# A change to a kernel

A Trainium2 kernel in raw Bass. Each change is traced through the code before it is run; then its result is given, and at the end why.

## The inputs

From the reference program:

~~~python
D_MODEL = 1024
BATCH = 1
SEQ = 512
DEPTH = 2
CHUNK = 64
Q_BLOCK = 128
EPS = 1e-6
SSD_HEAD_DIM = 64
SSD_WIDTH = D_MODEL // 2
SSD_HEADS = SSD_WIDTH // SSD_HEAD_DIM
SSD_GROUPS = 2
SSD_STATE = 64
CONV_WIDTH = 4
XBC_WIDTH = SSD_WIDTH + 2 * SSD_GROUPS * SSD_STATE
POOL_WINDOWS = (2, 4, 8, 16)
POOL_GROUPS = len(POOL_WINDOWS)
POOL_WIDTH = D_MODEL // 4
POOL_GROUP_DIM = POOL_WIDTH // POOL_GROUPS
SB_HEAD_DIM = 64
SB_WIDTH = D_MODEL // 4
SB_HEADS = SB_WIDTH // SB_HEAD_DIM
MIX_WIDTH = SSD_WIDTH + POOL_WIDTH + SB_WIDTH
IN_WIDTH = SSD_WIDTH + XBC_WIDTH + SSD_HEADS + POOL_WIDTH + 3 * SB_WIDTH
PEER_HEADS = 8
PEER_TOPK = 16
N_KEYS = 128
N_EXPERTS = N_KEYS * N_KEYS
PEER_QDIM = 256
PEER_HALF = PEER_QDIM // 2
PEER_BLOCK = 128
kernel_name = "hybrid_ssd_pool_stickbreak_peer"
_drawn_inputs = setup_inputs
def setup_inputs(seed: int = 0):
    key = jax.random.key(seed)
    ks = jax.random.split(key, 22)
    L, D = DEPTH, D_MODEL
    f32 = jnp.float32
    nrm = jax.random.normal
    dt0 = jnp.exp(jax.random.uniform(ks[9], (L, SSD_HEADS), f32,
                                     float(np.log(1e-3)), float(np.log(1e-1))))
    return {
        'x': nrm(ks[0], (BATCH, SEQ, D), f32),
        'c': nrm(ks[1], (BATCH, D), f32),
        'ada_w': nrm(ks[2], (L, D, 6 * D), f32) * (0.5 * D ** -0.5),
        'ada_b': nrm(ks[3], (L, 6 * D), f32) * 0.01,
        'mix_norm_g': 1.0 + 0.05 * nrm(ks[4], (L, D), f32),
        'ffn_norm_g': 1.0 + 0.05 * nrm(ks[5], (L, D), f32),
        'w_in': nrm(ks[6], (L, D, IN_WIDTH), f32) * D ** -0.5,
        'conv_w': nrm(ks[7], (L, CONV_WIDTH, XBC_WIDTH), f32) * CONV_WIDTH ** -0.5,
        'conv_b': nrm(ks[8], (L, XBC_WIDTH), f32) * 0.01,
        'dt_bias': dt0 + jnp.log(-jnp.expm1(-dt0)),
        'a_log': jnp.log(jax.random.uniform(ks[10], (L, SSD_HEADS), f32, 1.0, 16.0)),
        'd_skip': 1.0 + 0.05 * nrm(ks[11], (L, SSD_HEADS), f32),
        'ssd_norm_g': 1.0 + 0.05 * nrm(ks[12], (L, SSD_WIDTH), f32),
        'pool_w': nrm(ks[13], (L, POOL_GROUPS, POOL_GROUP_DIM, POOL_GROUP_DIM), f32) * POOL_GROUP_DIM ** -0.5,
        'pool_scale': 1.0 + 0.1 * nrm(ks[14], (L, POOL_WIDTH), f32),
        'w_out': nrm(ks[15], (L, MIX_WIDTH, D), f32) * MIX_WIDTH ** -0.5,
        'peer_wq': nrm(ks[16], (L, D, PEER_HEADS * PEER_QDIM), f32) * D ** -0.5,
        'peer_keys': nrm(ks[17], (L, PEER_HEADS, 2, N_KEYS, PEER_HALF), f32) * PEER_HALF ** -0.5,
        'peer_u': nrm(ks[18], (L, N_EXPERTS, D), f32) * D ** -0.5,
        'peer_v': nrm(ks[19], (L, N_EXPERTS, D), f32),
        'final_norm_g': 1.0 + 0.05 * nrm(ks[20], (D,), f32),
    }
def setup_inputs(seed=0):
    import zlib
    import numpy as np
    out = dict(_drawn_inputs(seed))
    spreads = {}
    factors = {'conv_b': 3.489}
    for name, (base, spread) in spreads.items():
        noise = np.random.default_rng([zlib.crc32(name.encode()), seed]).standard_normal(out[name].shape)
        drawn = base * np.exp(spread * noise) if base else spread * noise
        out[name] = jnp.asarray(drawn.astype(out[name].dtype))
    for name, factor in factors.items():
        out[name] = (out[name] * factor).astype(out[name].dtype)
    return out
~~~

## The kernel

This version passes the check below. Parts that the changes do not touch are left out, as marked.

~~~python
from contextlib import ExitStack
import concourse.bass as bass
from concourse import mybir
F32 = mybir.dt.float32
F32R = mybir.dt.float32r
U32 = mybir.dt.uint32
ALU = mybir.AluOpType
ACT = mybir.ActivationFunctionType
AX = mybir.AxisListType
P = 128
LAYERS = 2
D = 1024
KT = D // P
T = 512
NT = T // P
EPS = 1e-6
HEADS = 8
# ... lines 18 to 25 left out
N_Q = 16
N_KEYS = 128
OUT0 = N_IN
WQ0 = OUT0 + N_OUT
U0 = WQ0 + N_Q
EV0 = U0 + N_KEYS
STREAM = EV0 + N_KEYS
# ... lines 33 to 36 left out
ADA_SETS = 3
ADA_COLS = 2 * D
ADA_GROUPS = ADA_COLS // T
ADA_SLOTS = 3
# ... lines 41 to 43 left out
assert sorted(FIRST_ADA) == list(range(KT))
SEGS = 16
PH = 8
# ... lines 47 to 68 stand in the diff
GATHER0 = 37
POOL_LO1 = U0 + GATHER0 + 2
def quads_of(n):
    if not GATE0 <= n < GATE1:
        return []
    i = n - GATE0
    first = i // 2 * 3 + i % 2
    return [q for q in ([first] if i % 2 == 0 else [first, first + 1]) if q < QUADS]
assert [q for n in range(N_KEYS) for q in quads_of(n)] == list(range(QUADS))
STORES = 4
# ... lines 79 to 100 stand in the diff
PCOL = {}
_c = 0
for _n, _w in PARAMS:
# ... lines 104 to 110 left out
assert [c for n in range(N_Q - 1) for c in chunks_of(n)] == list(range(GAP_ADA, ADA_CHUNKS))
# ... lines 112 to 119 left out
class Steps:
# ... lines 121 to 128 left out
    def link(self, ins):
        ins.then_inc(self.sem, 1)
        self.n += 1
        self.eng.wait_ge(self.sem, self.n)
def build(nc, xT, cT, final_g, adaw, wst, params, keysT, u_0, u_1, v_0, v_1, g_dram, a_dram, outT):
    u_rows, v_rows = (u_0, u_1), (v_0, v_1)
    ctx = ExitStack()
    with ctx:
        def sb(name, shape, dt=F32, where=ctx):
            return where.enter_context(nc.sbuf_tensor(name, shape, dt))
        def sem(name):
            return ctx.enter_context(nc.semaphore(name))
        ident = sb("ident", [P, P])
        tri_le = sb("tri_le", [P, P])
        neg_ge = sb("neg_ge", [P, P], F32R)
        tri_lt = sb("tri_lt", [P, P])
        ones = sb("ones", [P, P])
# ... lines 146 to 152 stand in the diff
        fin_g = sb("fin_g", [P, KT])
        par = sb("par", [P, NPAR])
        mod = sb("mod", [P, 6, KT])
        mod_raw = sb("mod_raw", [P, 6 * KT])
        gs = sb("gs", [P, 2, KT])
        over_h = ExitStack()
        vacc = sb("vacc", [P, D], where=over_h)
# ... lines 160 to 165 stand in the diff
        w_lo = [sb(f"w_lo{s}", [P, KT, P], F32R) for s in range(2)]
        tiny = sb("tiny", [P, 16, 32])
        ssd_g = tiny[:, 0, 16:20]
# ... lines 169 to 171 left out
        def ada_place(n):
            late = n - ADA_CHUNKS
            if ADA_SLOTS <= late < GAP_ADA:
                rows = 4 * (late - ADA_SLOTS)
# ... lines 176 to 180 left out
            if n < KT:
                rows = Z0 if n == 6 else Q0
# ... lines 183 to 198 left out
        h32 = sb("h32", [P, KT, T], where=mixer)
# ... lines 200 to 219 left out
        early = ExitStack()
# ... lines 221 to 251 left out
        router = ExitStack()
# ... lines 253 to 258 left out
        spread = sb("spread", [P, P], where=router)
        sb("r_idx", [P, 3 * TG - P], where=router)
        topv = sb("topv", [P, NT, SEGS, TOPK], where=router)
# ... lines 262 to 269 stand in the diff
        gcoef = sb("gcoef", [P, UG], where=router)
        router.close()
# ... lines 272 to 279 stand in the diff
        pick = sb("pick", [P, HK, TOPK], where=r2)
        route = sb("route", [P, 3, HK], where=r2)
        gsum = sb("gsum", [P, 2, PH], where=r2)
# ... lines 283 to 300 stand in the diff
        sb("to_rows", [P, 29728 - 29056], where=late)
        ada_row = [sb(f"ada_row{s}", [P, T], where=late) for s in range(2)]
# ... lines 303 to 310 left out
        banks = ctx.enter_context(nc.psum_tensor("banks", [P, 8, T], F32))
        bank = [banks[:, i, :] for i in range(8)]
# ... lines 313 to 325 left out
        s_adam = sem("modulation_done")
        s_modr = sem("next_modulation_taken")
# ... lines 328 to 330 left out
        s_wl = sem("w_lo_ready")
# ... lines 332 to 343 left out
        s_dve = sem("dve_steps")
# ... lines 345 to 407 left out
        s_shift = sem("gate_exponent_ready")
        s_gexp = sem("gate_exp_ready")
        s_rt = sem("route_ready")
        s_rtt = sem("route_transposed")
# ... lines 412 to 414 left out
        s_hsh = sem("gather_rhs_shifted")
        s_htr = sem("gather_rhs_transposed")
        s_htv = sem("gather_rhs_ready")
        s_gidx = sem("gather_rows_known")
        s_xtr = sem("extra_rows_spread")
        s_gidx2 = sem("extra_gather_rows_known")
        s_htr2 = sem("extra_gather_rhs_spread")
        s_g = [sem(f"gathered{s}") for s in range(RING)]
        s_gd = sem("gathered_used")
        s_ga = sem("gather_gelu_ready")
        s_gm = sem("gate_matrices_done")
        s_gv = sem("gate_matrices_taken")
        s_gst = [sem(f"gates_stored{s}") for s in range(2)]
# ... lines 428 to 430 left out
        s_cp = sem("coef_product_ready")
        s_chi = sem("coef_hi_ready")
# ... lines 433 to 511 left out
        def _(pool):
# ... lines 513 to 545 left out
            def lo(l, n):
                g = l * STREAM + n
                pool.wait_ge(s_tile, g - 1)
                pool.wait_ge(s_wh, g + 1)
                pool.tensor_tensor(w_lo[g % 2][:, :, :].rearrange("p a b -> p (a b)"), w_raw[:, g % RAWS, :],
                                   w_hi[g % 2][:, :, :].rearrange("p a b -> p (a b)").bitcast(F32),
                                   ALU.subtract).then_inc(s_wl, 1)
            def gather(l, k):
                n = l * GATHERS + k
                if n >= RING:
                    pool.wait_ge(s_gd, n - RING + 1)
                if k == HK:
                    pool.wait_ge(s_gidx2, l + 1)
                rows = u_rows[l] if k < UG else v_rows[l]
                pool.indirect_dma_start(
                    out=ring[:, n % RING, :], out_offset=None, in_=rows[:, :],
                    in_offset=bass.IndirectOffsetOnAxis(ap=gidx[:, k % UG:k % UG + 1], axis=0)
                ).then_inc(s_g[n % RING], 16)
            for l in range(LAYERS):
# ... lines 565 to 567 left out
                        load_ada(1, c)
                for n in range(POOL_LO0, POOL_LO1):
# ... lines 570 to 583 stand in the diff
            def hi(l, n):
                g = l * STREAM + n
# ... lines 586 to 590 left out
                nc.scalar.activation(w_hi[g % 2][:, :, :].rearrange("p a b -> p (a b)"), w_raw[:, g % RAWS, :],
                                     ACT.Copy).then_inc(s_wh, 1)
            def norm_square(k):
                nc.scalar.activation(h32[:, k, :], x[:, k, :], ACT.Square).then_inc(s_sq, 1)
# ... lines 595 to 615 left out
            for l in range(LAYERS):
# ... lines 617 to 744 left out
                for n in range(N_Q):
# ... lines 746 to 748 left out
                    nc.scalar.activation(qT[:, s, :], bank[s][:, :], ACT.Copy).then_inc(s_taken, 1)
# ... lines 750 to 755 left out
                for n in range(N_KEYS):
                    for q in quads_of(n):
                        act.wait_ge(s_oh, l * QUADS + q + 1)
                        for t in range(QUAD):
                            oh = oneh[q % OH_SLOTS][:, 1, t, :]
                            ins = nc.scalar.activation(oh, oh, ACT.Copy, scale=idxT[:, 2, q * QUAD + t:q * QUAD + t + 1])
                        ins.then_inc(s_gh, 1)
                    hi(l, U0 + n + 2)
                    p = n // 2
# ... lines 765 to 793 stand in the diff
                            bank[2 + q % 2][:, :].rearrange("p (t e) -> p t e", t=QUAD),
# ... lines 795 to 813 stand in the diff
            for k in range(KT):
# ... lines 815 to 818 left out
        def _(pe):
            mm = nc.tensor.matmul
            steps = Steps(pe, None, s_pset)
            def project(l, n, s, tokens=None):
                t = slice(0, T) if tokens is None else tokens
                pe.wait_ge(s_wh, l * STREAM + n + 1)
                pe.wait_ge(s_wl, l * STREAM + n + 1)
# ... lines 826 to 868 left out
            for l in range(LAYERS):
# ... lines 870 to 1188 left out
                def u_tile(n, s):
                    project(l, U0 + n, s, tokens=slice(TG, T))
                def route_rows(tt):
                    pe.wait_ge(s_rt, l * (NT - 1) + tt)
                    for a in range(3):
# ... lines 1194 to 1206 stand in the diff
                scores(N_Q - 1, 1)
                u_tile(1, 1)
# ... lines 1209 to 1212 left out
                    pe.wait_ge(s_arg, l * 4 + 4)
                pe.wait_ge(s_hsh, l + 1)
# ... lines 1215 to 1231 stand in the diff
                steps.settle()
                per = GATE_LOOP // 2 * 3
                def gate_tiles(i, tiles):
                    for j in range(tiles):
                        u_tile(i * GATE_LOOP + (GATE0 + j), j % 2)
                        for u in quads_of(GATE0 + j):
                            pe.wait_ge(s_oh, l * QUADS + u + 1 + i * per)
                            pe.wait_ge(s_gh, l * QUADS + u + 1 + i * per)
                            pe.wait_ge(s_gv, l * QUADS + u + 1 + i * per)
# ... lines 1241 to 1247 left out
                for n in range(GATE0 + loops * GATE_LOOP, GATE1):
                    u_tile(n, n % 2)
                    for u in quads_of(n):
                        pe.wait_ge(s_oh, l * QUADS + u + 1)
                        pe.wait_ge(s_gh, l * QUADS + u + 1)
                        pe.wait_ge(s_gv, l * QUADS + u + 1)
# ... lines 1254 to 1260 left out
                def v_block(b, j, first=False, final=False):
                    pe.wait_ge(s_wh, l * STREAM + b + (EV0 + 1))
                    pe.wait_ge(s_wl, l * STREAM + b + (EV0 + 1))
                    pe.wait_ge(s_coef, l * N_KEYS + b + 1)
                    for k in (2, 3, 4, 5, 6, 7, 0, 1) if first else range(KT):
# ... lines 1266 to 1272 stand in the diff
                                pe.wait_ge(s_gd, (l + 1) * GATHERS)
                            nc.tensor.transpose(bank[k][:, 0:P], vacc[:, k * P:(k + 1) * P], ident[:, :])
                            last = mm(bank[k][:, P:TG], vacc2[:, k * P:(k + 1) * P], token_of[:, :], start=True, stop=True)
                            if k < KT - 1:
# ... lines 1277 to 1284 stand in the diff
                    for j in range(GROUP):
                        v_block(g * GROUP + j, j)
# ... lines 1287 to 1291 left out
        def _(dve):
# ... lines 1293 to 1295 left out
            def lo(l, n):
                g = l * STREAM + n
                if g == LAYERS * STREAM:
                    return
                if g >= 2:
                    dve.wait_ge(s_tile, g - 1)
                dve.wait_ge(s_wh, g + 1)
                v.tensor_tensor(w_lo[g % 2][:, :, :].rearrange("p a b -> p (a b)"), w_raw[:, g % RAWS, :],
                                w_hi[g % 2][:, :, :].rearrange("p a b -> p (a b)").bitcast(F32),
                                ALU.subtract).then_inc(s_wl, 1)
# ... lines 1306 to 1312 left out
            def modulated(l, which):
# ... lines 1314 to 1319 left out
                for k in range(KT):
                    dve.wait_ge(s_hh, l * HI_PARTS + (which * (KT + 5) + k + 1))
                    v.scalar_tensor_tensor(hL[:, k, :], h32[:, k, :], mod[:, 3 * which, k:k + 1],
                                           hH[:, k, :].bitcast(F32), ALU.add, ALU.subtract).then_inc(s_rhs, 1)
# ... lines 1324 to 1326 left out
            for j, p0, w in ((0, 0, 2), (0, 64, 4), (1, 0, 8), (1, 64, 16)):
                ins = v.tensor_scalar(inv_count[p0:p0 + 64, j, :], inv_count[p0:p0 + 64, j, :], float(w), None, ALU.min)
            ins.then_inc(s_const, 1)
            dve.wait_ge(s_const, 12)
# ... lines 1331 to 1338 stand in the diff
            for l in range(LAYERS):
                dve.wait_ge(s_par, (l + 1) * 16)
# ... lines 1341 to 1343 left out
                if l == 0:
# ... lines 1345 to 1347 left out
                    dve.wait_ge(s_adam, 1)
                m1 = mod[:, 0:2, :].rearrange("p a b -> p (a b)")
                sums = bank[4] if l == 0 else mod_raw
# ... lines 1351 to 1358 left out
                for k in range(KT):
                    ins = v.tensor_scalar(h32[:, k, :], h32[:, k, :], mod[:, 0, k:k + 1], None, ALU.add)
# ... lines 1361 to 1655 left out
                lo(l, WQ0 + 1)
                modulated(l, 1)
# ... lines 1658 to 1671 stand in the diff
                lo(l, WQ0 + 2)
                for n in range(N_Q + 1):
# ... lines 1674 to 1699 left out
                link(index_rows(N_Q - 1))
                steps.settle()
# ... lines 1702 to 1709 stand in the diff
                    dve.wait_ge(s_g[n % RING], (n // RING + 1) * 16)
                    acc = vacc if k < HK else vacc2
                    if k in (0, HK):
                        ins = v.tensor_scalar(acc[:, :], ring[:, n % RING, :], gcoef[:, k:k + 1], None, ALU.mult)
                    else:
                        dve.wait_ge(s_gd, n)
                        ins = v.scalar_tensor_tensor(acc[:, :], ring[:, n % RING, :], gcoef[:, k:k + 1], acc[:, :],
                                                     ALU.mult, ALU.add)
                    ins.then_inc(s_gd, 1)
                def one_hots(q):
# ... lines 1720 to 1722 left out
                    full = [P, 2, QUAD, P]
# ... lines 1724 to 1764 stand in the diff
                    gate = ggate[:, 0:HK] if tt == 0 else route[:, 2, :]
                    ins = v.tensor_tensor(gate.rearrange("p (h k) -> p h k", h=PH), bestv[:, :, :],
                                          gsum[:, 1, :].unsqueeze(2).broadcast_to([P, PH, TOPK]), ALU.mult)
# ... lines 1768 to 1785 stand in the diff
                def coefs(b):
                    g, j = b // GROUP, b % GROUP
                    s = g % 2
                    if j == 0:
# ... lines 1790 to 1809 stand in the diff
                        gather_u(k)
# ... lines 1811 to 1815 left out
                    if n == N_KEYS - 2:
# ... lines 1817 to 1828 stand in the diff
                    if b + 2 < N_KEYS:
# ... lines 1830 to 1916 left out
~~~

## The check

Each version is built for the chip and then run in the instruction-level simulator with its race detector on. The run must end, and the outputs must be finite and agree with the reference within bounds. A version can fail by a data race, a semaphore race, a deadlock, NaN or inf, wrong values, a read of memory that it has not written, or a refusal by the build. The simulator fills memory that was never written with NaN and refuses most reads of bytes that still belong to an earlier tile.

## Change 1, to the kernel above

~~~diff
--- before.py
+++ after.py
@@ -47,22 +47,33 @@
 TOPK = 16
 HK = PH * TOPK
 assert HK == P
-EXTRA = 16
+PAIR_BOXES = ((0, 1, 16), (1, 4, 8), (4, 8, 4), (8, 16, 1))
+PAIRS = sum((b - a) * w for a, b, w in PAIR_BOXES)
+assert all(any(a <= i < b and j < w for a, b, w in PAIR_BOXES) for i in range(TOPK) for j in range(TOPK)
+           if (i + 1) * (j + 1) <= TOPK)
+EXTRA = 32
+SLOTS = P // EXTRA
 TG = P + EXTRA
 TD = T - TG
 RAWS = 3
 GROUP = 4
 GROUPS = N_KEYS // GROUP
-GCHUNK = 64
+GKEPT = 2
+GWIDE = 64
 GSTORED = 4
-GLAST = TD - 5 * GCHUNK
+GCHUNK = (TD - GKEPT * GWIDE) // GSTORED
+GSPILL = GSTORED * GCHUNK
 QUAD = 4
 QUADS = TD // QUAD
-CHUNK_QUADS = GCHUNK // QUAD
-assert GLAST % QUAD == 0 and 0 < GLAST <= GCHUNK
-PICK_TILES = 10
-GATE0 = 44
-GATE1 = 106
+CHUNK_FIRST = [c * GCHUNK // QUAD for c in range(GSTORED)] + [(GSPILL + c * GWIDE) // QUAD for c in range(GKEPT + 1)]
+assert GCHUNK % QUAD == 0 and GSPILL + GKEPT * GWIDE == TD and CHUNK_FIRST[-1] == QUADS
+def chunk_of(q):
+    c = max(c for c in range(GSTORED + GKEPT) if CHUNK_FIRST[c] <= q)
+    return c, q - CHUNK_FIRST[c]
+ROW_STOP = {2: 20, 3: 28, 4: 38}
+EXP_AT = (6, 13, 21, 30)
+GATE0 = 42
+GATE1 = 102
 GATE_LOOP = 8
 OH_SLOTS = 4
 POOL_LO0 = U0 + 2
@@ -79,22 +90,26 @@
 STORE_KEYS = N_KEYS // STORES
 def stores_of(n):
     return [(c, part) for c in range(GSTORED) for part in range(STORES)
-            if (c + 1) * CHUNK_QUADS - 1 in quads_of(n - part)]
+            if CHUNK_FIRST[c + 1] - 1 in quads_of(n - part)]
 assert sum(len(stores_of(n)) for n in range(N_KEYS)) == GSTORED * STORES
 RING = 5
 UG = HK + EXTRA
 GATHERS = 2 * UG
+EARLY_GATHERS = (0, 4, 5, 5)
+EARLY = sum(EARLY_GATHERS)
+POOL_GATHER_AT = [12, 13, 14, 15, 16, 20, 21, 22, 23, 28, 29, 30, 31, 32, 36, 37]
 U_GATHERS = [0] * N_KEYS
 for _n in range(GATHER0, GATE0):
-    U_GATHERS[_n] = 2 if _n < GATHER0 + 4 else 1
+    U_GATHERS[_n] = 1 if _n % 2 else 2
 for _n in range(GATE0, GATE1):
-    U_GATHERS[_n] = 2 if len(quads_of(_n + 1)) < 2 or _n % GATE_LOOP == 0 or _n % 16 == 12 else 1
+    U_GATHERS[_n] = 2 if len(quads_of(_n + 1)) < 2 or _n % 4 == 2 else 1
 for _n in range(GATE1, N_KEYS - 1):
-    U_GATHERS[_n] = 2 if _n % 3 == 2 else 1
-U_GATHERS[GATHER0] += UG - sum(U_GATHERS)
-assert sum(U_GATHERS) == UG and U_GATHERS[N_KEYS - 1] == 0, sum(U_GATHERS)
-V_GATHERS = [0] + [2 if _b % 8 == 3 or _b % 64 == 34 else 1 for _b in range(1, N_KEYS - 1)] + [0]
-assert sum(V_GATHERS) == UG
+    U_GATHERS[_n] = 2 if _n % 5 in (1, 3) else 1
+U_GATHERS[GATE1 + 4] = U_GATHERS[GATE1 + 14] = 1
+assert sum(U_GATHERS) + EARLY == UG and U_GATHERS[N_KEYS - 1] == 0, sum(U_GATHERS)
+POOL_GATE_LO = [n for n in range(GATE0, GATE1) if len(quads_of(n - 1)) == 2]
+V_GATHERS = [0] + [2 if _b % 4 == 3 or _b in (33, 65, 97) else 1 for _b in range(1, N_KEYS - 1)] + [0]
+assert sum(V_GATHERS) == UG, sum(V_GATHERS)
 PARAMS = [("ada_b", 48), ("g_mix", KT), ("g_ffn", KT), ("conv_w", 24), ("conv_b", 6), ("ssd_g", 4),
           ("pool_scale", 2), ("d_skip", 4), ("dt_bias", HEADS), ("a_log", HEADS),
           ("w_dt", KT * HEADS), ("pool_w", 2 * P)]
@@ -146,7 +161,8 @@
         iota = sb("iota", [P, P])
         inv_count = sb("inv_count", [P, 2, PAD])
         htok2 = sb("htok2", [P, D])
-        slot_of = sb("slot_of", [P, PH])
+        slot_of = sb("slot_of", [P, SLOTS])
+        pair_start = sb("pair_start", [P, TOPK])
         token_of = sb("token_of", [P, EXTRA])
         x = sb("x", [P, KT, T])
         cond = sb("cond", [P, KT])
@@ -160,6 +176,10 @@
         vacc2 = sb("vacc2", [P, D], where=over_h)
         over_h.close()
         hH = sb("hH", [P, KT, T], F32R)
+        over_l = ExitStack()
+        c_hi_late = sb("c_hi_late", [P, 2, TD], F32R, where=over_l)
+        c_lo_late = sb("c_lo_late", [P, 3, TD], F32R, where=over_l)
+        over_l.close()
         hL = sb("hL", [P, KT, T], F32R)
         w_raw = sb("w_raw", [P, RAWS, D])
         w_hi = [sb(f"w_hi{s}", [P, KT, P], F32R) for s in range(2)]
@@ -262,8 +282,8 @@
         topi = sb("topi", [P, NT, SEGS, TOPK], where=router)
         act_out = sb("act_out", [P, 2, 2, TD], where=router)
         ring = sb("ring", [P, RING, D], where=router)
-        htok = sb("htok", [P, D], where=router)
-        coef = htok[:, 0:2 * TD].rearrange("p (s t) -> p s t", s=2)
+        coef = sb("coef", [P, 2, TD], where=router)
+        sb("r_coef", [P, D - 2 * TD], where=router)
         gidx = sb("gidx", [P, UG], U32, where=router)
         ggate = sb("ggate", [P, UG], where=router)
         gact = sb("gact", [P, UG], where=router)
@@ -272,8 +292,9 @@
         r2 = ExitStack()
         i16 = sb("i16", [P, 2, NT, TOPK], U32, where=r2)
         sc2 = sb("sc2", [P, NT, N_KEYS], where=r2)
-        cand = sb("cand", [P, PH, TOPK * TOPK], where=r2)
-        cand2 = sb("cand2", [P, PH, TOPK * TOPK], where=r2)
+        cand = sb("cand", [P, PH, PAIRS], where=r2)
+        cand2 = sb("cand2", [P, PH, PAIRS], where=r2)
+        narrow = sb("narrow", [P, 2, HK], where=r2)
         bestv = sb("bestv", [P, PH, TOPK], where=r2)
         bestp = sb("bestp", [P, PH, TOPK], U32, where=r2)
         posu = sb("posu", [P, 2, HK], U32, where=r2)
@@ -283,18 +304,23 @@
         r2.close()
         r3 = ExitStack()
         oneh = [sb(f"oneh{s}", [P, 2, QUAD, P], where=r3) for s in range(2)]
-        stage = [sb(f"stage{s}", [P, N_KEYS, GCHUNK], where=r3) for s in range(2)]
+        stages = sb("stages", [P, 2, N_KEYS, GWIDE], where=r3)
         sb("r3_idx", [P, 20256 - 18432], where=r3)
         oneh += [sb(f"oneh{s}", [P, 2, QUAD, P], where=r3) for s in range(2, OH_SLOTS)]
         r3.close()
-        last_gates = stage[1][:, :, :].rearrange("p e t -> p (e t)")[:, 0:N_KEYS * GLAST].rearrange("p (e t) -> p e t", e=N_KEYS)
+        def gate_home(c):
+            if c >= GSTORED:
+                return stages[:, c % 2, :, :]
+            return stages[:, c % 2, :, :].rearrange("p e t -> p (e t)")[:, 0:N_KEYS * GCHUNK].rearrange("p (e t) -> p e t", e=N_KEYS)
         ex = ExitStack()
         gates = [sb(f"gates{s}", [P, GSTORED, GROUP, GCHUNK], where=ex) for s in range(2)]
-        sb("ex_to_last", [P, 16384 - 2048], where=ex)
+        sb("ex_to_gates", [P, 18432 - 2 * GSTORED * GROUP * GCHUNK], where=ex)
         act_in = [sb(f"act_in{s}", [P, 2, 2, TD], where=ex) for s in range(2)]
-        c_hi = sb("c_hi", [P, GROUP, TD], F32R, where=ex)
-        c_lo = sb("c_lo", [P, GROUP, TD], F32R, where=ex)
+        c_hi_first = sb("c_hi_first", [P, 2, TD], F32R, where=ex)
+        c_lo_first = sb("c_lo_first", [P, 1, TD], F32R, where=ex)
         ex.close()
+        c_hi = [c_hi_first[:, 0, :], c_hi_first[:, 1, :], c_hi_late[:, 0, :], c_hi_late[:, 1, :]]
+        c_lo = [c_lo_first[:, 0, :]] + [c_lo_late[:, s, :] for s in range(3)]
         late = ExitStack()
         sb("late_pad", [P, 22912], where=late)
         ada_buf = sb("ada_buf", [P, ADA_SLOTS, ADA_COLS], where=late)
@@ -570,14 +596,25 @@
                     if n == POOL_LO0:
                         pool.wait_ge(s_wl, l * STREAM + n)
                     lo(l, n)
-                    if n == U0 + 2 * PICK_TILES:
+                    if n - U0 == POOL_GATHER_AT[0]:
                         if l == 0:
                             pool.wait_ge(s_adam, 2 * ADA_SETS)
                         pool.wait_ge(s_gidx, l + 1)
-                    if 0 <= n - (U0 + 2 * PICK_TILES) < RING:
-                        gather(l, n - (U0 + 2 * PICK_TILES))
-                for k in range(RING, GATHERS):
+                    if n - U0 in POOL_GATHER_AT:
+                        gather(l, POOL_GATHER_AT.index(n - U0))
+                k = len(POOL_GATHER_AT)
+                used = EARLY
+                for n in range(GATHER0, GATE1):
+                    used += U_GATHERS[n]
+                    if n + 2 in POOL_GATE_LO:
+                        pool.wait_ge(s_wl, l * STREAM + U0 + n + 2)
+                        lo(l, U0 + n + 2)
+                    while k < used + RING:
+                        gather(l, k)
+                        k += 1
+                while k < GATHERS:
                     gather(l, k)
+                    k += 1
         @block.scalar
         def _(act):
             steps = Steps(act, s_act)
@@ -765,29 +802,26 @@
                     if n % 2 == 0 and l * GROUPS + p // 2 > 0:
                         act.wait_ge(s_ast[p % 2], (l * GROUPS + p // 2) * 16)
                     nc.scalar.activation(act_out[:, p % 2, n % 2, :], bank[n % 2][:, 0:TD], ACT.Gelu).then_inc(s_taken, 1)
-                    if n == 1:
-                        act.wait_ge(s_htr, l + 1)
-                        for h in range(2):
-                            nc.scalar.activation(htok[:, h * T:(h + 1) * T], bank[6 + h][:, :], ACT.Copy).then_inc(s_htv, 1)
-                    if n == 2 * PICK_TILES + 1:
+                    if n == ROW_STOP[2] + 1:
                         act.wait_ge(s_htr2, l + 1)
                         for h in range(2):
-                            nc.scalar.activation(htok2[:, h * T:(h + 1) * T], bank[6 + h][:, :], ACT.Copy).then_inc(s_htv, 1)
-                    tt, m = n // PICK_TILES, n % PICK_TILES
-                    if tt < NT and m == 6:
-                        act.wait_ge(s_shift, l * NT + tt + 1)
+                            nc.scalar.activation(htok2[:, h * T:(h + 1) * T], bank[3 + h][:, :], ACT.Copy).then_inc(s_htv, 1)
+                    if n in EXP_AT:
+                        act.wait_ge(s_shift, l * NT + EXP_AT.index(n) + 1)
                         nc.scalar.activation(bestv[:, :, :], bestv[:, :, :], ACT.Exp).then_inc(s_gexp, 1)
-                    if 2 <= tt <= NT and m == 1:
+                    for tt in range(2, NT + 1):
+                        if n != ROW_STOP[tt] + 1:
+                            continue
                         act.wait_ge(s_rtt, l * (NT - 1) + tt - 1)
                         t0 = EXTRA if tt == 2 else 0
                         nc.scalar.activation(idxT[:, :, (tt - 2) * P - EXTRA + t0:(tt - 1) * P - EXTRA],
                                              bank[2][:, 0:3 * P].rearrange("p (a b) -> p a b", a=3)[:, :, t0:P],
                                              ACT.Copy).then_inc(s_idx, 1)
                     for q in quads_of(n):
-                        c, i = q // CHUNK_QUADS, q % CHUNK_QUADS
+                        c, i = chunk_of(q)
                         if i == 0 and c >= 2:
                             act.wait_ge(s_gst[c % 2], (l * (GSTORED // 2) + c // 2) * STORES * 16)
-                        home = stage[c % 2] if c <= GSTORED else last_gates
+                        home = gate_home(c)
                         act.wait_ge(s_gm, l * QUADS + q + 1)
                         nc.scalar.activation(
                             home[:, :, i * QUAD:(i + 1) * QUAD].rearrange("p e t -> p t e"),
@@ -795,19 +829,19 @@
                             ACT.Copy).then_inc(s_gv, 1)
                     for c, part in stores_of(n):
                         e = slice(part * STORE_KEYS, (part + 1) * STORE_KEYS)
-                        act.wait_ge(s_gv, l * QUADS + (c + 1) * CHUNK_QUADS + 2)
+                        act.wait_ge(s_gv, l * QUADS + CHUNK_FIRST[c + 1] + 2)
                         act.dma_start(g_dram[c][:, e, :].rearrange("p e t -> p (e t)"),
-                                      stage[c % 2][:, e, :].rearrange("p e t -> p (e t)")).then_inc(s_gst[c % 2], 16)
+                                      gate_home(c)[:, e, :].rearrange("p e t -> p (e t)")).then_inc(s_gst[c % 2], 16)
                     if n >= N_KEYS - 2:
                         b = n - (N_KEYS - 2)
                         act.wait_ge(s_cp, l * N_KEYS + b + 1)
-                        nc.scalar.activation(c_hi[:, b, :], coef[:, b, :], ACT.Copy).then_inc(s_chi, 1)
+                        nc.scalar.activation(c_hi[b], coef[:, b, :], ACT.Copy).then_inc(s_chi, 1)
                 act.wait_ge(s_gd, l * GATHERS + UG)
                 nc.scalar.activation(gcoef[:, :], gact[:, :], ACT.Gelu).then_inc(s_ga, 1)
                 for b in range(N_KEYS):
                     if b + 2 < N_KEYS:
                         act.wait_ge(s_cp, l * N_KEYS + b + 3)
-                        nc.scalar.activation(c_hi[:, (b + 2) % GROUP, :], coef[:, b % 2, :], ACT.Copy).then_inc(s_chi, 1)
+                        nc.scalar.activation(c_hi[(b + 2) % GROUP], coef[:, b % 2, :], ACT.Copy).then_inc(s_chi, 1)
                     if b < N_KEYS - 1:
                         hi(l, EV0 + b + 2)
             root_table()
@@ -1194,13 +1228,15 @@
                         last = nc.tensor.transpose(bank[2][:, a * P:(a + 1) * P], route[:, a, :], ident[:, :])
                     last.then_inc(s_rtt, 1)
                 def extra_rhs():
-                    pe.wait_ge(s_htv, l * 4 + 2)
+                    if l == 0:
+                        pe.wait_ge(s_modr, 1)
                     for k in range(KT):
-                        last = nc.tensor.transpose(bank[6 + k // 4][:, k % 4 * P:(k % 4 + 1) * P],
+                        last = nc.tensor.transpose(bank[3 + k // 4][:, k % 4 * P:(k % 4 + 1) * P],
                                                    htok2[:, k * P:(k + 1) * P], ident[:, :])
                     last.then_inc(s_htr2, 1)
                 def extra_rows():
                     pe.wait_ge(s_rt, l * (NT - 1) + 1)
+                    pe.wait_ge(s_htv, l * 2 + 2)
                     mm(bank[3][:, 0:3 * HK], spread[0:32, :],
                        route[0:32, :, :].rearrange("p a j -> p (a j)"), start=True, stop=True).then_inc(s_xtr, 1)
                 u_tile(0, 0)
@@ -1215,17 +1251,18 @@
                 for k in range(KT):
                     last = nc.tensor.transpose(bank[6 + k // 4][:, k % 4 * P:(k % 4 + 1) * P], h32[:, k, 0:P], ident[:, :])
                 last.then_inc(s_htr, 1)
-                with pe.Fori(1, PICK_TILES) as i:
+                with pe.Fori(1, ROW_STOP[2] // 2) as i:
                     for j in range(2):
                         u_tile(i * 2 + j, j)
                 for tt in range(2, NT + 1):
-                    u_tile(tt * PICK_TILES, 0)
-                    u_tile(tt * PICK_TILES + 1, 1)
+                    u_tile(ROW_STOP[tt], 0)
+                    u_tile(ROW_STOP[tt] + 1, 1)
                     if tt == 2:
                         extra_rhs()
+                    if tt == 3:
                         extra_rows()
                     route_rows(tt - 1)
-                    with pe.Fori(tt * PICK_TILES // 2 + 1, (tt + 1) * PICK_TILES // 2 if tt < NT else GATE0 // 2) as i:
+                    with pe.Fori(ROW_STOP[tt] // 2 + 1, ROW_STOP[tt + 1] // 2 if tt < NT else GATE0 // 2) as i:
                         for j in range(2):
                             u_tile(i * 2 + j, j)
                 pe.wait_ge(s_idx, l * (NT - 1) + NT - 1)
@@ -1266,7 +1303,7 @@
                         if first and k < 2:
                             pe.wait_ge(s_taken, l * TAKEN + TAKEN + 1 + k)
                         for w, c in ((w_hi, c_hi), (w_hi, c_lo), (w_lo, c_hi)):
-                            last = mm(bank[k][:, TG:T], w[j % 2][:, k, :], c[:, j, :],
+                            last = mm(bank[k][:, TG:T], w[j % 2][:, k, :], c[j],
                                       start=(first and w is w_hi and c is c_hi), stop=(final and w is w_lo))
                         if final:
                             if k == 0:
@@ -1277,8 +1314,7 @@
                                 last.then_inc(s_out, 1)
                     last.then_inc(s_tile, 1)
                 pe.wait_ge(s_gv, l * QUADS + QUADS + 2)
-                if l == 0:
-                    pe.wait_ge(s_modr, 1)
+                pe.wait_ge(s_gd, l * GATHERS + HK)
                 for j in range(GROUP):
                     v_block(j, j, first=(j == 0))
                 with pe.Fori(1, GROUPS - 1) as g:
@@ -1331,8 +1367,15 @@
             v.reciprocal(inv_count[:, :, :], inv_count[:, :, :]).then_inc(s_const, 1)
             dve.wait_ge(s_const, 13)
             v.reduce_sum(dt_sum, ident[:, :].rearrange("p (j r) -> p r j", j=4)[:, 0:HEADS, :], AX.X).then_inc(s_const, 1)
-            v.reduce_sum(slot_of[:, :], ident[:, :].rearrange("p (s j) -> p s j", s=PH), AX.X)
-            v.reduce_sum(token_of[:, :], ident[:, :].rearrange("p (s j) -> p j s", s=PH), AX.X)
+            v.reduce_sum(slot_of[:, :], ident[:, :].rearrange("p (s j) -> p s j", s=SLOTS), AX.X)
+            v.reduce_sum(token_of[:, :], ident[:, :].rearrange("p (s j) -> p j s", s=SLOTS), AX.X)
+            rank = iota[:, 0:TOPK]
+            part = [tiny[:, 1 + i, 0:TOPK] for i in range(3)]
+            v.tensor_scalar(part[0], rank, 8.0, 8.0, ALU.mult, ALU.add)
+            link(v.tensor_scalar(part[1], rank, 4.0, 24.0, ALU.mult, ALU.add))
+            link(v.scalar_tensor_tensor(part[2], rank, 16.0, part[0], ALU.mult, ALU.min))
+            link(v.scalar_tensor_tensor(part[0], rank, 48.0, part[1], ALU.add, ALU.min))
+            link(v.tensor_tensor(pair_start[:, :], part[2], part[0], ALU.min))
             v.memset(eps_x, D * EPS).then_inc(s_const, 1)
             v.memset(eps_y, 2 * P * EPS).then_inc(s_const, 1)
             v.memset(tiny[:, 15, 0:1], 0.0).then_inc(s_gate, 1)
@@ -1658,14 +1701,14 @@
                 dve.wait_ge(s_rhs, l * RHS_PARTS + RHS_PARTS)
                 link(v.tensor_tensor(h32[:, :, 0:TG], h32[:, :, 0:TG], mod[:, 3, :].unsqueeze(2).broadcast_to([P, KT, TG]),
                                      ALU.add))
-                v.tensor_copy(spread[:, :].rearrange("p (s j) -> p s j", s=PH),
-                              ident[:, 0:EXTRA].unsqueeze(1).broadcast_to([P, PH, EXTRA]))
-                v.tensor_copy(htok2[:, :].rearrange("p (k s j) -> p k s j", k=KT, s=PH),
-                              h32[:, :, P:TG].unsqueeze(2).broadcast_to([P, KT, PH, EXTRA])).then_inc(s_hsh, 1)
+                v.tensor_copy(spread[:, :].rearrange("p (s j) -> p s j", s=SLOTS),
+                              ident[:, 0:EXTRA].unsqueeze(1).broadcast_to([P, SLOTS, EXTRA]))
+                v.tensor_copy(htok2[:, :].rearrange("p (k s j) -> p k s j", k=KT, s=SLOTS),
+                              h32[:, :, P:TG].unsqueeze(2).broadcast_to([P, KT, SLOTS, EXTRA])).then_inc(s_hsh, 1)
                 each = lambda f: [f(tt) for tt in range(NT)][-1]
                 mark = steps.mark
                 scored = lambda n, tt: bank[2 + n % 2][:, tt * P:(tt + 1) * P]
-                rest = (sc2[:, :, :], cand2[:, 0:2, :].rearrange("p h (a b) -> p (h a) b", a=2))
+                rest = (sc2[:, :, :], cand2[:, :, :].rearrange("p (t h) e -> p t (h e)", t=NT))
                 def index_rows(n):
                     return v.tensor_copy(topi[:, :, n:n + 1, :].rearrange("p t a k -> p t (a k)"), i16[:, n % 2, :, :])
                 listed = 0
@@ -1702,8 +1745,8 @@
                 def gather_u(k):
                     n = l * GATHERS + k
                     dve.wait_ge(s_g[n % RING], (n // RING + 1) * 16)
-                    rhs = htok if k < HK else htok2
-                    v.tensor_tensor_reduce(ring[:, n % RING, :], ring[:, n % RING, :], rhs[:, :], 1.0, 0.0,
+                    rhs = banks[:, 6:8, :].rearrange("p a t -> p (a t)") if k < HK else htok2[:, :]
+                    v.tensor_tensor_reduce(ring[:, n % RING, :], ring[:, n % RING, :], rhs, 1.0, 0.0,
                                            ALU.mult, ALU.add, gact[:, k:k + 1]).then_inc(s_gd, 1)
                 def gather_v(k):
                     n = l * GATHERS + UG + k
@@ -1724,41 +1767,67 @@
                     v.tensor_tensor(oneh[q % OH_SLOTS][:, :, :, :], iota[:, :].unsqueeze(1).unsqueeze(1).broadcast_to(full),
                                     idxT[:, 0:2, q * QUAD:(q + 1) * QUAD].unsqueeze(3).broadcast_to(full),
                                     ALU.is_equal).then_inc(s_oh, 1)
-                second_at = bank[5][:, 0:HK].rearrange("p (h k) -> p h k", h=PH)
-                pos_at = bank[5][:, 0:2 * HK].rearrange("p (a j) -> p a j", a=2)
-                rows_at = bank[5][:, 2 * HK:4 * HK].rearrange("p (h i k) -> p h i k", h=PH, i=2)
-                for tt in range(NT):
+                first_at = bank[5][:, 0:HK]
+                second_at = first_at.rearrange("p (h k) -> p h k", h=PH)
+                col_at = bank[5][:, HK:2 * HK]
+                top_at = bank[5][:, HK:HK + PH]
+                step_at = bank[5][:, 2 * HK:3 * HK].rearrange("p (h k) -> p h k", h=PH)
+                row_at = bank[5][:, 3 * HK:4 * HK].rearrange("p (h k) -> p h k", h=PH)
+                full = [P, PH, TOPK, TOPK]
+                each = lambda f: [f(h) for h in range(PH)][-1]
+                pk = pick[:, :, :]
+                pk4 = pk.rearrange("p (h k) j -> p h k j", h=PH)
+                def first_rows(tt):
+                    ti = topi[:, tt:tt + 1, :, :].rearrange("p t (h i) k -> p (t h) i k", i=2)
+                    link(v.tensor_copy(row_at, ti[:, :, 0, :]))
+                    v.tensor_copy(step_at[:, :, 0:1], ti[:, :, 0, 0:1])
+                    link(v.tensor_tensor(step_at[:, :, 1:TOPK], ti[:, :, 0, 1:TOPK], row_at[:, :, 0:TOPK - 1], ALU.subtract))
+                    v.tensor_copy(row_at, ti[:, :, 1, :])
+                def candidates(tt):
                     tv = topv[:, tt:tt + 1, :, :].rearrange("p t (h i) k -> p (t h) i k", i=2)
-                    ti = topi[:, tt:tt + 1, :, :].rearrange("p t (h i) k -> p (t h) i k", i=2)
-                    full = [P, PH, TOPK, TOPK]
-                    each = lambda f: [f(h) for h in range(PH)][-1]
-                    v.tensor_copy(rows_at, ti)
                     link(v.tensor_copy(second_at, tv[:, :, 1, :]))
-                    link(v.tensor_tensor(cand[:, :, :].rearrange("p h (a b) -> p h a b", a=TOPK),
-                                         tv[:, :, 0, :].unsqueeze(3).broadcast_to(full),
-                                         second_at.unsqueeze(2).broadcast_to(full), ALU.add))
+                    o = 0
+                    for a, b, w in PAIR_BOXES:
+                        box = [P, PH, b - a, w]
+                        ins = v.tensor_tensor(cand[:, :, o:o + (b - a) * w].rearrange("p h (a b) -> p h a b", b=w),
+                                              tv[:, :, 0, a:b].unsqueeze(3).broadcast_to(box),
+                                              second_at[:, :, 0:w].unsqueeze(2).broadcast_to(box), ALU.add)
+                        o += (b - a) * w
+                    link(ins)
+                def best_pairs():
                     link(each(lambda h: v.max(bestv[:, h, 0:8], cand[:, h, :])))
                     each(lambda h: v.max_index(bestp[:, h, 0:8], bestv[:, h, 0:8], cand[:, h, :]))
                     link(each(lambda h: v.match_replace(cand2[:, h, :], bestv[:, h, 0:8], cand[:, h, :], -3.0e38)))
                     link(each(lambda h: v.max(bestv[:, h, 8:16], cand2[:, h, :])))
                     link(each(lambda h: v.max_index(bestp[:, h, 8:16], bestv[:, h, 8:16], cand2[:, h, :])))
-                    link(v.tensor_copy(gsum[:, 0, :], bestv[:, :, 0]))
-                    v.tensor_tensor(bestv[:, :, :], bestv[:, :, :],
-                                    gsum[:, 0, :].unsqueeze(2).broadcast_to([P, PH, TOPK]),
+                def shifted():
+                    link(v.tensor_copy(top_at, bestv[:, :, 0]))
+                    v.tensor_tensor(bestv[:, :, :], bestv[:, :, :], top_at.unsqueeze(2).broadcast_to([P, PH, TOPK]),
                                     ALU.subtract).then_inc(s_shift, 1)
+                def decoded():
                     flat = bestp[:, :, :].rearrange("p h k -> p (h k)")
-                    v.tensor_scalar(posu[:, 0, :], flat, 4, None, ALU.logical_shift_right)
-                    link(v.tensor_scalar(posu[:, 1, :], flat, 15, None, ALU.bitwise_and))
-                    link(v.tensor_copy(pos_at, posu[:, :, :]))
-                    for a in range(2):
-                        pk = pick[:, :, :]
-                        pk4 = pick[:, :, :].rearrange("p (h k) j -> p h k j", h=PH)
-                        link(v.tensor_tensor(pk, pos_at[:, a, :].unsqueeze(2).broadcast_to([P, HK, TOPK]),
-                                             iota[:, 0:TOPK].unsqueeze(1).broadcast_to([P, HK, TOPK]), ALU.is_equal))
-                        link(v.tensor_tensor(pk4, pk4, rows_at[:, :, a, :].unsqueeze(2).broadcast_to(full), ALU.mult))
-                        if a == 0 and tt >= 2:
-                            dve.wait_ge(s_rtt, l * (NT - 1) + tt - 1)
-                        link(v.reduce_sum(route[:, a, :], pk, AX.X))
+                    (_, i1, w0), (_, i2, w1), (_, i3, w2), (_, _, w3) = PAIR_BOXES
+                    at1 = w0
+                    at2 = at1 + (i2 - i1) * w1
+                    at3 = at2 + (i3 - i2) * w2
+                    link(v.tensor_copy(first_at, flat))
+                    v.tensor_scalar(narrow[:, 0, :], first_at, float(at1), float(w1 - w0), ALU.is_ge, ALU.mult)
+                    link(v.tensor_scalar(col_at, first_at, float(at2), float(w2 - w1), ALU.is_ge, ALU.mult))
+                    link(v.scalar_tensor_tensor(narrow[:, 1, :], narrow[:, 0, :], float(w0 - 1), col_at, ALU.add, ALU.add))
+                    link(v.tensor_scalar(col_at, first_at, float(at3), float(w3 - w2), ALU.is_ge, ALU.mult))
+                    link(v.tensor_tensor(posu[:, 0, :], narrow[:, 1, :], col_at, ALU.add))
+                    link(v.tensor_tensor(posu[:, 1, :], flat, posu[:, 0, :], ALU.bitwise_and))
+                    link(v.tensor_copy(col_at, posu[:, 1, :]))
+                def picked(tt, a):
+                    at, of, op, rows = ((first_at, pair_start[:, :], ALU.is_ge, step_at),
+                                        (col_at, iota[:, 0:TOPK], ALU.is_equal, row_at))[a]
+                    link(v.tensor_tensor(pk, at.unsqueeze(2).broadcast_to([P, HK, TOPK]),
+                                         of.unsqueeze(1).broadcast_to([P, HK, TOPK]), op))
+                    link(v.tensor_tensor(pk4, pk4, rows.unsqueeze(2).broadcast_to(full), ALU.mult))
+                    if a == 0 and tt >= 2:
+                        dve.wait_ge(s_rtt, l * (NT - 1) + tt - 1)
+                    link(v.reduce_sum(route[:, a, :], pk, AX.X))
+                def gated(tt):
                     dve.wait_ge(s_gexp, l * NT + tt + 1)
                     link(v.reduce_sum(gsum[:, 0, :], bestv[:, :, :], AX.X))
                     link(v.reciprocal(gsum[:, 1, :], gsum[:, 0, :]))
@@ -1768,18 +1837,40 @@
                     if tt == 0:
                         v.scalar_tensor_tensor(gidx[:, 0:HK], route[:, 0, :], float(N_KEYS), route[:, 1, :],
                                                ALU.mult, ALU.add).then_inc(s_gidx, 1)
+                        dve.wait_ge(s_gidx, l + 1)
                     else:
                         ins.then_inc(s_rt, 1)
-                    if tt == 0:
-                        dve.wait_ge(s_gidx, l + 1)
+                if l == 0:
+                    dve.wait_ge(s_adam, 2 * ADA_SETS)
+                    v.tensor_copy(mod_raw[:, :], bank[4][:, 0:6 * KT]).then_inc(s_modr, 1)
+                gathered = 0
+                for tt in range(NT):
+                    first_rows(tt)
+                    candidates(tt)
+                    best_pairs()
+                    shifted()
+                    decoded()
+                    early = EARLY_GATHERS[tt]
+                    if tt == 1:
+                        dve.wait_ge(s_htr, l + 1)
+                    for a in range(2):
+                        for _ in range(early // 3):
+                            gather_u(gathered)
+                            gathered += 1
+                        picked(tt, a)
+                    for _ in range(early - 2 * (early // 3)):
+                        gather_u(gathered)
+                        gathered += 1
+                    gated(tt)
                 def extra_gathers():
                     dve.wait_ge(s_xtr, l + 1)
-                    own = pick[:, 0:3 * PH, :]
-                    sums = pick[:, 3 * PH:3 * PH + 3, :]
-                    link(v.tensor_tensor(own.rearrange("p (a s) r -> p a s r", a=3),
-                                         bank[3][:, 0:3 * HK].rearrange("p (a s r) -> p a s r", a=3, s=PH),
-                                         slot_of[:, :].unsqueeze(1).unsqueeze(3).broadcast_to([P, 3, PH, EXTRA]), ALU.mult))
-                    link(v.reduce_sum(sums, own.rearrange("p (a s) r -> p a r s", a=3), AX.X))
+                    spare = pick[:, :, :].rearrange("p a b -> p (a b)")
+                    own = spare[:, 0:3 * HK]
+                    sums = spare[:, 3 * HK:3 * HK + 3 * EXTRA].rearrange("p (a r) -> p a r", a=3)
+                    link(v.tensor_tensor(own.rearrange("p (a s r) -> p a s r", a=3, s=SLOTS),
+                                         bank[3][:, 0:3 * HK].rearrange("p (a s r) -> p a s r", a=3, s=SLOTS),
+                                         slot_of[:, :].unsqueeze(1).unsqueeze(3).broadcast_to([P, 3, SLOTS, EXTRA]), ALU.mult))
+                    link(v.reduce_sum(sums, own.rearrange("p (a s r) -> p a r s", a=3, s=SLOTS), AX.X))
                     v.tensor_copy(ggate[:, HK:UG], sums[:, 2, :])
                     v.scalar_tensor_tensor(gidx[:, HK:UG], sums[:, 0, :], float(N_KEYS), sums[:, 1, :],
                                            ALU.mult, ALU.add).then_inc(s_gidx2, 1)
@@ -1790,20 +1881,20 @@
                         dve.wait_ge(s_gin[s], (l * (GROUPS // 2) + g // 2 + 1) * 16)
                         dve.wait_ge(s_ain[s], (l * (GROUPS // 2) + g // 2 + 1) * 16)
                     act = act_in[s][:, j // 2, j % 2, :]
-                    cut = (GSTORED * GCHUNK, (GSTORED + 1) * GCHUNK)
-                    v.tensor_tensor(coef[:, b % 2, 0:cut[0]].rearrange("p (c t) -> p c t", c=GSTORED),
-                                    act[:, 0:cut[0]].rearrange("p (c t) -> p c t", c=GSTORED),
+                    v.tensor_tensor(coef[:, b % 2, 0:GSPILL].rearrange("p (c t) -> p c t", c=GSTORED),
+                                    act[:, 0:GSPILL].rearrange("p (c t) -> p c t", c=GSTORED),
                                     gates[s][:, :, j, :], ALU.mult)
-                    v.tensor_tensor(coef[:, b % 2, cut[0]:cut[1]], act[:, cut[0]:cut[1]], stage[0][:, b, :], ALU.mult)
-                    v.tensor_tensor(coef[:, b % 2, cut[1]:TD], act[:, cut[1]:TD], last_gates[:, b, :],
-                                    ALU.mult).then_inc(s_cp, 1)
+                    v.tensor_tensor(coef[:, b % 2, GSPILL:TD].rearrange("p (c t) -> p c t", c=GKEPT),
+                                    act[:, GSPILL:TD].rearrange("p (c t) -> p c t", c=GKEPT),
+                                    stages[:, :, b, :], ALU.mult).then_inc(s_cp, 1)
                 def coef_low(b):
                     dve.wait_ge(s_chi, l * N_KEYS + b + 1)
-                    v.tensor_tensor(c_lo[:, b % GROUP, :], coef[:, b % 2, :], c_hi[:, b % GROUP, :].bitcast(F32),
+                    v.tensor_tensor(c_lo[b % GROUP], coef[:, b % 2, :], c_hi[b % GROUP].bitcast(F32),
                                     ALU.subtract).then_inc(s_coef, 1)
-                k = 0
+                k = EARLY
+                assert gathered == EARLY
                 extra_gathers()
-                dve.wait_ge(s_htv, 4 * l + 4)
+                dve.wait_ge(s_htv, 2 * l + 2)
                 dve.wait_ge(s_wl, l * STREAM + POOL_LO1)
                 for n in range(GATHER0, N_KEYS):
                     for _ in range(U_GATHERS[n]):
@@ -1817,12 +1908,12 @@
                         dve.wait_ge(s_gv, (l + 1) * QUADS + 2)
                     if n >= N_KEYS - 2:
                         coefs(n - (N_KEYS - 2))
-                    lo(l, U0 + n + 2)
+                    if n + 2 not in POOL_GATE_LO:
+                        if n + 1 in POOL_GATE_LO:
+                            dve.wait_ge(s_wl, l * STREAM + U0 + n + 2)
+                        lo(l, U0 + n + 2)
                     if n >= N_KEYS - 2:
                         coef_low(n - (N_KEYS - 2))
-                    if l == 0 and n == GATHER0:
-                        dve.wait_ge(s_adam, 2 * ADA_SETS)
-                        v.tensor_copy(mod_raw[:, :], bank[4][:, 0:6 * KT]).then_inc(s_modr, 1)
                 assert k == UG
                 k = 0
                 for b in range(N_KEYS):
~~~

### Trace

1. Hunks in order.
 - Constants: 64 candidate pairs replace 256; EXTRA 32, SLOTS 4, TG 160, TD 352, GCHUNK (352-128)/4 = 56, new CHUNK_FIRST, ROW_STOP, EXP_AT, GATE0/1 and gather schedules.
 - SBUF: `slot_of` resized; `pair_start`, `narrow`, `c_hi_late`, `c_lo_late` and `stages` added; `htok` removed; `coef` given its own tensor.
 - Pool: gathers are interleaved with `lo`, and some gate-phase `lo` calls move to Pool.
 - ACT: the `htok` copy goes, `htok2` comes from banks 3 and 4, Exp runs at tiles 6, 13, 21, 30, index copies at ROW_STOP+1.
 - PE: `extra_rhs` targets banks 3/4 with `s_modr`, `extra_rows` adds `s_htv` and moves to tt == 3, and the v phase waits on `s_gd`.
 - DVE: constants, box candidates, new decode, early gathers, `gather_u` from banks 6 and 7, `mod_raw` moved earlier, coefficient products reshaped.

2. Does the candidate layout decode properly? The boxes hold 16, 24, 16 and 8 pairs, so starts are 0, 16, 40, 56 and PAIRS = 64. The masks are 15, 15-8 = 7, 7-4 = 3, 3-3 = 0. Start 16 is a multiple of 8 and 40 of 4, so `bitwise_and` gives the column. `pair_start` by formula: r=0 gives 0, r=1 min(16,16,28) = 16, r=4 gives 40, r=5 gives min(48,44) = 44, r=8 gives 56, r=15 gives 63. The sum of `step_at` over starts not above the position telescopes to row[i]. The values are right.

3. Are the decode operands legal? `step_at` takes `ti` in SBUF and `row_at` in PSUM. `posu[:, 0]` takes `narrow` and `col_at`. Each instruction has at most one PSUM tensor input, and PSUM writes are fp32. `top_at` shares columns with `col_at`, but `link(v.tensor_copy(first_at, flat))` stands between the reader in `shifted` and the first `col_at` write. `cand2` as `p (t h) e -> p t (h e)` is 4 x 128, matching `sc2`.

4. Space in the router overlay: `act_out` loses 64 floats, `ring` is unchanged, `coef` plus `r_coef` is 704+320 = 1024, the size of the old `htok`, and the four UG arrays grow by 4 x 16 = 64. The end stays put. `c_hi_late` plus `c_lo_late` is 5 x 352 = 1760 floats over `hL`, which holds 4096. Its coefficient use comes at tiles 126 and later for slots 0 and 1. Slot 2 is written only after `hi`/`lo` have moved to the v stream, though `c_hi[2]`, at b=0 of the final ACT loop, needs the last u projection finished. ACT first waits `s_gd` for all UG gathers, then `s_cp` for b=2; coefs(2) reads `act_in`; the deciding load lines are left out.

5. Can banks 6 and 7 be overwritten while `gather_u` reads them? DVE waits `s_htr, l + 1` at tt == 1 before any gather. Gates use banks 2 and 3 and u tiles use 0 and 1. The first v block is held by `pe.wait_ge(s_gd, l * GATHERS + HK)`. That wait covers the 128 users.

6. Does Pool deadlock with DVE? Gathers 0..4 go at tiles 12..16 after `s_gidx`. Gather 5 at tile 20 needs s_gd 1, supplied in tt = 1. In tt = 2 DVE takes gather 4, then waits s_rtt 1, which needs PE tile 21; Pool reaches `lo` 21 after gather 5. Gathers 6, 7, 8 come at 21, 22, 23 needing s_gd 2, 3, 4. In tt = 3 gather 9 (tile 28) needs s_gd 5, and DVE then waits s_rtt 2, which needs tile 29. The last, 15 at tile 37, needs 11 while 14 are consumed. ACT Exp at 30 needs shift 4, issued before gather 9. No cycle.

7. Are banks 3 and 4 safe for `extra_rhs`? `mod_raw` is copied from bank 4 before `s_modr`, and PE waits for it. `extra_rows` overwrites bank 3 after `pe.wait_ge(s_htv, l * 2 + 2)`, when ACT has read both banks.

8. Which `route` does `extra_rows` read? It multiplies `spread[0:32, :]` by `route[0:32, :, :]`, meant for tokens 128..159, tile 1. Formerly it ran at tt == 2, before `route_rows(1)` raised `s_rtt`. Now at tt = 2 PE runs tiles 20 and 21, `extra_rhs`, then `route_rows(1)`, which raises s_rtt to 1 (l = 0). On DVE, `picked(2, 0)` has `dve.wait_ge(s_rtt, l * (NT - 1) + tt - 1)` = 1. It is thereby released and `link(v.reduce_sum(route[:, a, :], pk, AX.X))` overwrites `route` with tile 2; `gated(2)` overwrites `route[:, 2, :]`. PE reaches `extra_rows` only after tiles 28 and 29.

9. Does another wait order these? `extra_rows` waits `s_rt` 1, satisfied by tile 1, and `s_htv` 2, set by ACT at tile 21. Neither covers DVE's tile 2 writes. Through Pool, `lo` 29 follows gather 9, which waited s_gd 5; that is gather 4, issued before `picked(2, 0)`. Through ACT, tiles up to 27 include no Exp later than number 3, whose `s_shift` also precedes `picked(2, 0)`. `s_rt` 2 is waited for only in `route_rows(2)`, after `extra_rows`. So PE's read of `route[0:32]` and DVE's writes of tile 2 have no order. The Trainium skill's overview says engines run independently and unsynchronised access to one memory is a hazard.

10. What value is read? PE at tile 29 is likely late, so `route` would hold tile 2's rows for tokens 256..287. The extra gathers of tokens 128..159 would then use wrong experts and gates. Either order conflicts: tile 2's write may land before, during or after the read, and only an unenforced late write would save the value. The tile 3 write is ordered, since it waits s_rtt 2, raised after `extra_rows`.

11. Remaining places: the gate chunks are 14 quads each for four, then 16 and 16, totalling 88 = QUADS. `gate_home` for 4 and 5 uses slots 0 and 1, matching `stages[:, :, b, :]` in the product. `extra_gathers` uses 384+96 floats of `pick`, which holds 2048.

12. Weighing: the schedule, decode and space checks show no earlier fault. The moved `extra_rows` reads `route` after its release to DVE, and the missing order exists on every schedule. The race detector should report it before output comparison; wrong values would be the secondary effect. A data race on `route` is forecast.

Verdict before the run: it fails with a data race (chance of passing: 5 in 100).

### Result

The version failed with a data race.

~~~text
RaceCondition: Single-core race (core 0)
READ(route) without proper synchronization with prior op WRITE(route) which is DVE instruction #854, but this READ is only synchronized with DVE instructions through #851.
Prior Instruction I-18089 : DVE TensorReduce wait:S[route_transposed]>=1 out=[dt.float32@route_set:[[384, 128], [1, 128]]] in=[dt.float32@pick_set:[[2048, 128], [16, 128], [1, 16]]] op=AluOpType.add axis=AxisListType.X  update:S[dve_steps]++1
Current Instruction I-12384 :  PE Matmult wait:S[gather_rhs_ready]>=2 out=[dt.float32@banks_set+1536:[[4096, 128], [1, 384]]] in=[dt.float32@route_set:[[384, 32], [1, 384]], dt.float32@spread_set:[[128, 32], [1, 128]]] start_tensor_calc=True stop_tensor_calc=True tile_size=(32, 128) tile_position=(0, 0)  update:S[extra_rows_spread]++1
Prior Instruction Traceback:
  File 
~~~

## Trying a fix

Step 8 found this fault. The prior write, DVE #854 behind `route_transposed` >= 1, is the `reduce_sum` into `route` of `picked(2, 0)`; the read behind `gather_rhs_ready` >= 2 is `extra_rows`, moved after `route_rows(1)`. The read has to precede that release.

~~~diff
--- before.py
+++ after.py
@@ -1260,5 +1260,4 @@
                     if tt == 2:
                         extra_rhs()
-                    if tt == 3:
                         extra_rows()
                     route_rows(tt - 1)
~~~

With `extra_rows` back at tt == 2, its matmul precedes the transposes that raise `s_rtt`, so tile 2 cannot overwrite `route` first. The new wait for `s_htv` at that place is met by ACT at tile 21, ahead of its own waits for `s_shift` 3 and `s_rtt` 1, so no cycle appears. DVE reads bank 3 before any one-hots let the gate matmuls in. Later gate and v phases have not yet run, which is the main remaining risk. Chance of passing: 77 in 100.

The patched version passed the check.

The pass shows that the check finds no race, deadlock or value error in the patched version, which was not run on a chip. The patch cures the fault: PE reads `route` before it raises `s_rtt`. It gives up the later placement, so PE waits for both `s_htv` copies between tile 21 and `route_rows(1)`. The try's "The read has to precede that release" is stricter than needed: by the printed lines a DVE wait for `s_xtr` just before `picked(2, 0)`, after `gather_u(4)`, would order the write after the read and keep that placement; no run tried it. The try's sentence on bank 3 and the one-hots rests on left-out lines, since the calls of `one_hots` are not printed.

## Why change 1 failed

The rule, from the message: PE's read must be ordered with DVE's write. Before the change the place of `extra_rows()` ahead of `route_rows(tt - 1)` at tt == 2 gave that order. PE's order with DVE up to #851 is likely that of `gather_u(4)`.

A chip would be exposed too (not run): the Trainium skill's architecture overview calls unsynchronised access by two engines a real hazard, and tile 2's experts and gates could replace tile 1's.

The trace in hindsight. The forecast was right. Steps 8 and 9 decided it.

Step 4 is false in "Its coefficient use comes at tiles 126 and later for slots 0 and 1": `c_hi[0]`, `c_hi[1]` and `c_lo[0]` lie in the `ex` overlay, and of the four operands written there only `c_lo[1]` lies over `hL`, written at n = 127. The step never closed that write. `lo(l, U0 + n + 2)` before `coef_low(1)` does: it waits `s_tile` until tile 127 is done.

Step 4's close for slot 2 rested on left-out load lines, but these do not decide it: the same `lo` wait stands before `coefs(2)` on DVE, and `s_cp` carries that order to ACT's write of `c_hi[2]`. Step 10's "likely" late PE is a guess about timing. The patched version leaves the decode, overlay and early-gather lines as they are, so the check accepts them there.

To carry over. When a reader of a reused buffer is moved on its engine, check whether it still precedes the increment that releases the next writer. If it does not, look for another wait that orders the two, and trace each remaining wait to the exact last access it covers.
